# A change to a kernel

A Trainium2 kernel in Tile. Each change is traced through the code before it is run; then its result is given, and at the end why.

## The inputs

From the reference program:

~~~python
D_MODEL = 1024
BATCH = 1
SEQ = 256
DEPTH = 1
CTX_LEN = 256
GRID_W = 64
EPS = 1e-6
ATT_HEADS = 8
ATT_KV_HEADS = 2
ATT_GROUP = ATT_HEADS // ATT_KV_HEADS
HEAD_DIM = 128
ROPE_PAIRS_PER_AXIS = HEAD_DIM // 4
ROPE_THETA = 10000.0
Q_BLOCK = 128
GLA_HEADS = 4
GLA_DK = 64
GLA_DV = 128
GLA_RANK = 16
GLA_TAU = 16.0
GLA_CHUNK = 64
HY_WIDTH = 512
HY_ORDER = 2
HY_BANDS = 16
HY_EMB = 1 + 2 * HY_BANDS
HY_FFN = 64
HY_DECAY_SLOW = -math.log(1e-2) / 1.5
HY_DECAY_FAST = -math.log(1e-2) / 0.3
N_EXPERTS = 16
N_GROUPS = 4
EXPERTS_PER_GROUP = N_EXPERTS // N_GROUPS
TOP_K = 2
D_EXPERT = 512
N_BRANCH = 3
ATT_Q_W = ATT_HEADS * HEAD_DIM
ATT_KV_W = ATT_KV_HEADS * HEAD_DIM
GLA_K_W = GLA_HEADS * GLA_DK
GLA_V_W = GLA_HEADS * GLA_DV
KV_SPLITS = (ATT_KV_W, ATT_KV_W, GLA_K_W, GLA_V_W, 2 * GLA_RANK)
REST_SPLITS = (ATT_Q_W, GLA_K_W, GLA_V_W, 3 * HY_WIDTH, N_BRANCH * D_MODEL)
N_KV_COLS = sum(KV_SPLITS)
N_IN = N_KV_COLS + sum(REST_SPLITS)
DEPTH_2 = 2
PLE_DIM = 256
def setup_inputs(seed=0):
    out = dict(first_inputs(seed))
    for name, value in second_inputs(seed + 1).items():
        if name != "x":
            out[name + "_2"] = value
    return out
def setup_inputs(seed=0):
    import zlib
    import numpy as np
    out = dict(_drawn_inputs(seed))
    spreads = {}
    factors = {'q_norm_g': 8.0,
     'k_norm_g': 8.0,
     'gla_ba': 8.0,
     'gla_norm_g': 5.134,
     'hy_conv_b': 4.454,
     'hy_pos_b1': 8.0,
     'hy_sin_freq': 8.0,
     'hy_pos_b2': 5.719,
     'hy_decay': 2.85,
     'ab_q_norm_2': 8.0,
     'ab_kv_norm_2': 8.0,
     'c_subln_2': 8.0,
     'ffn_conv_b_2': 8.0}
    for name, (base, spread) in spreads.items():
        noise = np.random.default_rng([zlib.crc32(name.encode()), seed]).standard_normal(out[name].shape)
        drawn = base * np.exp(spread * noise) if base else spread * noise
        out[name] = jnp.asarray(drawn.astype(out[name].dtype))
    for name, factor in factors.items():
        out[name] = (out[name] * factor).astype(out[name].dtype)
    return out
~~~

## The kernel

This version passes the check below. Parts that the changes do not touch are left out, as marked.

~~~python
import math
from contextlib import ExitStack
import numpy as np
import concourse.bass as bass
import concourse.tile as tile
from concourse import mybir
F32 = mybir.dt.float32
F32R = mybir.dt.float32r
I32 = mybir.dt.int32
AF = mybir.ActivationFunctionType
OP = mybir.AluOpType
AX = mybir.AxisListType.X
PSUM = bass.MemoryType.PSUM
N = 256
D = 1024
CAP = 64
N_EXP = 16
ALPHA = 4 ** 0.25
LAMBDA_INIT = 0.8 - 0.6 * math.exp(-0.3)
FF = 2816
CGROUPS = {
    "base": "ident ones pick up ones16 slots prio invf_a invf_b",
# ... lines 23 to 29 left out
def shape_constants():
# ... lines 31 to 33 left out
    same = (s // 64) == (t // 64)
# ... lines 35 to 44 left out
    one["pick"] = np.tile(s % 32 == 0, (1, 128))
# ... lines 46 to 49 left out
    one["slots"] = np.tile(np.arange(64)[None, :] / 16, (128, 2))
    one["prio"] = np.tile((16 - np.arange(16))[None, :], (128, 1))
# ... lines 52 to 79 left out
    for nm, rot in (("invf_a", 16), ("invf_b", 32)):
        e = np.arange(0, rot, 2, dtype=f32) / f32(rot)
        one[nm] = np.tile((f32(1) / (f32(500000.0) ** e).astype(f32)).astype(f32)[None, :], (128, 1))
# ... lines 83 to 87 left out
    one["lnc"] = lnc.transpose(1, 0, 2).reshape(128, 512)
    cols, groups, at, n = {}, {}, [], 0
    for g, names in CGROUPS.items():
        start = n
        for k in names.split():
            v = np.asarray(one[k], dtype=f32)
            cols[k] = (g, slice(n - start, n - start + v.shape[1]))
            at.append(v)
            n += v.shape[1]
        groups[g] = slice(start, n)
    masks = np.stack([(s <= t) & same, (s >= t) & same]).astype(np.int32).transpose(1, 0, 2)
    return cols, groups, np.ascontiguousarray(np.concatenate(at, 1)), np.ascontiguousarray(masks.reshape(128, 256))
CCOLS, CSPAN, CDATA, CMASK = shape_constants()
def pack(w, kt, cols):
    k, m = w.shape
    v = w.reshape(k // (128 * kt), kt, 128, m // cols, cols)
    return np.ascontiguousarray(v.transpose(3, 0, 2, 1, 4)).reshape(-1, 128, kt * cols)
def feat(v):
    return np.ascontiguousarray(v.reshape(-1, 128).T)
def lay_out(I):
    out = {"cdata": CDATA, "cmask": CMASK}
    w_mod, w_in = I["w_mod"][0], I["w_in"][0]
    out["x"], out["ctx"] = I["x"][0], I["ctx"][0]
    out["mod1"] = np.ascontiguousarray(w_mod[:, :2048].reshape(8, 128, 2048))
    out["mod2"] = np.ascontiguousarray(w_mod[:, 2048:].reshape(8, 128, 2, 2048).transpose(2, 0, 1, 3)).reshape(16, 128, 2048)
    eo = np.concatenate([np.arange(0, 128, 2), np.arange(1, 128, 2)])
# ... lines 114 to 126 left out
    out["w_out"] = pack(I["w_out"][0], 2, 1024)
    wg, wu, wd = (I["moe_w_" + k][0] for k in ("gate", "up", "down"))
    out["moe_gu"] = np.concatenate([pack(np.concatenate([wg[e], wu[e]], 1), 2, 1024) for e in range(N_EXP)], 0)
    out["moe_down"] = np.concatenate([pack(wd[e], 2, 1024) for e in range(N_EXP)], 0)
    ab = I["ab_w_in_2"][0]
    out["ab_a"] = pack(ab[:, :1536], 4, 512)
# ... lines 133 to 172 left out
    out["norm2_g"] = I["norm2_g"]
    out["pos"] = I["positions_2"].reshape(2, 128).T
    for i in range(2):
        for k in ("ln_mix", "ln_ffn"):
            out[f"{k}_gb{i}"] = np.ascontiguousarray(np.concatenate([I[f"{k}_g_2"][i], I[f"{k}_b_2"][i]]))[None]
    return {k: np.ascontiguousarray(v) for k, v in out.items()}
PAR = [("c", 16), ("b_mod1", 16), ("norm1_g", 8), ("conv_w", 36), ("conv_b", 12), ("router_w", 128), ("subln", 1)]
for _i in range(2):
    PAR += [(f"fconv_w{_i}", 66), (f"fconv_b{_i}", 22)]
ROW_A = [("kg", 128), ("kgs", 128), ("qg", 128), ("qgs", 128)]
ROW_B = [("router_b", 16), ("ab_q_g", 384), ("ab_kv_g", 256)]
def offsets(spec):
    out, n = {}, 0
    for k, w in spec:
        out[k] = slice(n, n + w)
        n += w
    return out, n
PCOLS, NPAR = offsets(PAR)
ROWS = {"row_a": offsets(ROW_A), "row_b": offsets(ROW_B)}
def stream_order():
    o = []
    def add(name, lo, hi, kt, cols, cut="k"):
        for i in range(lo, hi):
            o.append((name, i, kt, cols, cut))
    add("mod1", 0, 8, 1, 2048, None)
    add("w_aq", 0, 4, 4, 512)
    add("w_kv", 0, 2, 4, 512)
# ... lines 200 to 203 left out
    for b in range(3):
        for j in range(4):
            add("w_brg", 4 * (2 - b) + j, 4 * (2 - b) + j + 1, 8, 256, "c")
            if b:
                add("mod2", m2, m2 + 1, 1, 2048, None)
                m2 += 1
            if b == 1 and j == 1:
                add("w_gog", 0, 2, 4, 512)
        if b == 0:
            add("w_hyu", 0, 6, 8, 256, "c")
            add("w_br_att", 0, 4, 8, 256, "c")
        else:
            for j in range(2):
                add("w_br_gla" if b == 1 else "w_br_hy", j, j + 1, 4, 512, "c")
                add("mod2", m2, m2 + 2, 1, 2048, None)
                m2 += 2
    add("w_out", 0, 4, 2, 1024, "c")
    for e in range(N_EXP + 1):
        if e < N_EXP:
            add("moe_gu", 4 * e, 4 * e + 4, 2, 1024, None)
        if e:
            add("moe_down", 2 * e - 2, 2 * e, 2, 1024, None)
    add("ab_c", 0, 4, 4, 336)
    add("ab_a", 0, 6, 4, 512)
    add("ab_q", 0, 2, 3, 384, "3")
    add("ab_kv", 0, 1, 2, 1024)
    add("ab_out", 0, 4, 2, 1024, "c")
    for i in range(2):
        if i:
            for n in range(4):
                add("c_qk", 2 * n, 2 * n + 2, 4, 512)
                add("c_v", n, n + 1, 8, 256)
            add("c_out", 0, 4, 2, 1024, "c")
        add(f"ple_proj{i}", 0, 1, 2, 1024)
        for j in range(11):
            add(f"ffn_gate{i}", j, j + 1, 8, 256, "c")
            add(f"ffn_up{i}", j, j + 1, 8, 256, "c")
            if j in range(1, 9):
                add(f"ffn_down{i}", j - 1, j, 2, 1024)
        add(f"ffn_down{i}", 8, 11, 2, 1024)
        add(f"ple_gate{i}", 0, 4, 4, 512)
    return o
BUFS = {"u8": 19, "u4": 8, "u2": 6, "u1": 3, "uh": 4, "us": 7}
RAW = {None: 3, "mod1": 8, "moe_gu": 9, "moe_down": 9}
PIECES = {"k": 2, "c": 2, "3": 3, "": 1}
AHEAD = {None: 3}
NEAR = 4
class Clocked:
    now = {"P": 0.0, "S": 0.0, "V": 0.0}
    there, last, table = {}, 0.0, None
    def __init__(self, engine, kind):
        self.engine, self.kind = engine, kind
    def __getattr__(self, name):
        f = getattr(self.engine, name)
        if "dma" in name:
            return f
        def call(*args, **kw):
            aps = [x for x in (*args, *kw.values()) if hasattr(x, "tensor") and hasattr(x, "shape")]
            k = self.kind
            n = math.prod(aps[0].shape[1:])
            if k == "P":
                fast = len(aps) > 2 and aps[2].dtype == F32R and n >= 256
                cost = n / 2400 * (1 if fast else 4)
            else:
                if "in_" in kw or len(aps) > 1:
                    n = max(n, math.prod(aps[1].shape[1:]))
                cost = 0.07 + n / 1000 + (0.18 if "accum_out" in kw else 0)
                if k == "S" and args[2] not in (Clocked.table, AF.Copy, AF.Identity, AF.Square, AF.Abs):
                    Clocked.table = args[2]
                    cost += 1.3
            t = Clocked.now[k]
            for x in aps[1:]:
                at, by = Clocked.there.get(x.tensor.name, (0, k))
                t = max(t, at + (0.0 if k == by == "P" else 0.13))
            t += cost
            Clocked.now[k] = t
# ... lines 280 to 284 left out
class Side:
    def __init__(self):
        self.jobs = []
    def add(self, gen):
        self.jobs.append([gen, max(Clocked.now["S"], Clocked.now["V"]) + 0.15])
        return gen
    def step(self):
        job = self.jobs[0]
        Clocked.last = 0.0
        wait = next(job[0], self)
        if wait is self:
            self.jobs.pop(0)
        elif wait:
            job[1] = Clocked.now["P"] + wait
        else:
            job[1] = Clocked.last + 0.15
    def tick(self):
        if self.jobs and Clocked.now["P"] >= self.jobs[0][1]:
            self.step()
    def finish(self, g):
        while any(j[0] is g for j in self.jobs):
            self.step()
def program(ctx, tc, A, out, dump=None):
    nc = tc.nc
    dump = dump or (lambda *a: None)
    ctx.enter_context(tc.manual_schedule())
    sb = ctx.enter_context(tc.tile_pool(name="sb", bufs=1))
    pp = ctx.enter_context(tc.tile_pool(name="pp", bufs=8, space=PSUM))
    V, S, G, P = nc.vector, nc.scalar, nc.gpsimd, nc.tensor
    V, S, P = Clocked(V, "V"), Clocked(S, "S"), Clocked(P, "P")
    Clocked.now.update(P=0.0, S=0.0, V=0.0)
    Clocked.there.clear()
    uid = [0]
    def T(shape, name, dt=F32, tag=None):
        n = 4
        for s in shape[1:]:
            n *= s
        if tag is None:
            for t, lim in (("us", 128), ("uh", 512), ("u1", 1024), ("u2", 2048), ("u4", 4096), ("u8", 8192)):
                if n <= lim:
                    tag = t
                    break
        uid[0] += 1
        t = sb.tile(list(shape), dt, tag=tag, bufs=BUFS.get(tag, 1), name=f"{name}{uid[0]}")
        return t
    def T2(shape, name):
        n = 4 * math.prod(shape[1:])
        if n > 4096:
            return T(shape, name + "H", F32R), T(shape, name + "L", F32R)
        t = T([shape[0], 2, *shape[1:]], name, F32R)
        return t[:, 0], t[:, 1]
    def PS(name="ps"):
        uid[0] += 1
        t = pp.tile([128, 512], F32, tag="ps", bufs=8, name=f"{name}{uid[0]}")
        return t
    def mm3(ps, aH, aL, bH, bL, start, stop):
        P.matmul(ps, aH, bH, start=start, stop=False)
        P.matmul(ps, aH, bL, start=False, stop=False)
        P.matmul(ps, aL, bH, start=False, stop=stop)
    def split(h, l, src):
        S.activation(h, src, AF.Copy)
        V.tensor_tensor(l, src, h, op=OP.subtract)
    def bcast(ap, cols):
        return bass.AP(tensor=ap.tensor, offset=ap.offset, ap=[[0, 128], [1, cols]])
    def rsqrt(v, n, tag="us"):
        y = T([128, n], "rs", tag=tag)
        a = T([128, n], "rsa", tag=tag)
        V.tensor_scalar(y.bitcast(I32), v.bitcast(I32), -0.5, 1597463007.0, op0=OP.mult, op1=OP.add)
        for _ in range(3):
            V.tensor_tensor(a, y, y, op=OP.mult)
            V.scalar_tensor_tensor(a, a, -0.5, v, op0=OP.mult, op1=OP.mult)
            V.scalar_tensor_tensor(y, a, 1.5, y, op0=OP.add, op1=OP.mult)
        return y
    def rsqrt1(v, eps):
        w, y, a = (T([128, 1], "rs") for _ in range(3))
        V.tensor_scalar(w, v, eps, -0.5, op0=OP.add, op1=OP.mult)
        V.tensor_scalar(y.bitcast(I32), w.bitcast(I32), -0.5, 519526879.0, op0=OP.mult, op1=OP.add)
        for _ in range(3):
            V.tensor_scalar(a, y, y, w, op0=OP.mult, op1=OP.mult)
            V.scalar_tensor_tensor(y, a, 1.5, y, op0=OP.add, op1=OP.mult)
        return y
    order = stream_order()
    pieces = [(i, u) for i, o in enumerate(order) for u in range(PIECES.get(o[4], 1))]
    raws, halves = {}, {}
    pos = {"raw": 0, "split": 0, "take": 0}
    def load(depth=None):
        at = order[pieces[min(pos["take"], len(pieces) - 1)][0]][0]
        while pos["raw"] < len(order) and len(raws) < (depth or RAW.get(at, RAW[None])):
            i = pos["raw"]
            name, b, kt, cols, _ = order[i]
            t = T([128, kt, cols], "raw", tag="u8")
            nc.sync.dma_start(t.rearrange("p k c -> p (k c)"), A[name][b])
            raws[i] = t
            pos["raw"] += 1
    def stream(depth=0):
        load()
        here = pieces[min(pos["take"], len(pieces) - 1)][0]
        depth = depth or AHEAD.get(order[here][0], AHEAD[None])
        while pos["split"] < len(pieces) and len(halves) <= depth:
            i, u = pieces[pos["split"]]
            if i > here + NEAR:
                break
            name, b, kt, cols, cut = order[i]
            if cut is not None:
                if i not in raws:
                    break
                w = raws[i]
                n = PIECES[cut]
                if cut in "k3":
                    w = w[:, u * (kt // n):(u + 1) * (kt // n)]
                elif cut == "c":
                    w = w[:, :, u * (cols // 2):(u + 1) * (cols // 2)]
                halves[i, u] = T2(list(w.shape), "w")
                split(*halves[i, u], w)
                if u == n - 1:
                    raws.pop(i)
                    load()
            pos["split"] += 1
    def take(name, b, u=0):
        i, v = pieces[pos["take"]]
        assert order[i][:2] == (name, b) and u == v, (order[i], v, name, b, u)
        stream()
        pos["take"] += 1
        return halves.pop((i, u)) if order[i][4] is not None else raws.pop(i)
    side = Side()
    def lin_tok(name, first, nk, xs, mts, cols, evac, sub=None, cut=2, hold=0, ready=None):
        ps = {m: PS() for m in mts}
        at, n, kept = 0, nk * cut, []
        def go(m, w, at, last):
            c = sub.get(m, cols) if sub else cols
            kt = w[0].shape[1]
            for k in range(kt):
                h, l = xs(at + k, m)
                mm3(ps[m][:, :c], h, l, w[0][:, k, :c], w[1][:, k, :c], at + k == 0, last and k == kt - 1)
            if last:
                evac(m, ps[m])
            side.tick()
        for i in range(n):
            w = take(name, first + i // cut, i % cut)
            if i == 0 and ready:
                ready(mts[0])
            for m in mts[:1] if i < hold else mts:
                go(m, w, at, i == n - 1)
            if i < hold:
                kept.append((w, at))
            at += w[0].shape[1]
            if i == min(hold, n) - 1:
                for m in mts[1:]:
                    if ready:
                        ready(m)
                    for w, a in kept:
                        go(m, w, a, i == n - 1 and a == kept[-1][1])
                kept = []
    def lin_two(name, xs, evac, ready):
        ps = {(n, m): PS() for n in range(2) for m in range(2)}
        for part in ((0, 1, 2, 3, 4, 5), (6, 7)):
            kept = []
            for m in range(2):
                for j, i in enumerate(part):
                    n, u = divmod(i, 4)
                    if m == 0:
                        kept.append(take(name, 2 * n + u // 2, u % 2))
                    if i == 0 and m:
                        ready()
                    w = kept[j]
# ... lines 450 to 454 left out
    def lin_feat(wh, wl, j, x, ps):
        kt = wh.shape[1]
        c = slice(j * 128, j * 128 + 128)
        for k in range(kt):
            h, l = x(k)
            mm3(ps, wh[:, k, c], wl[:, k, c], h, l, k == 0, k == kt - 1)
    def feat_block(name, b, x, per=1):
        for u in range(2):
            wh, wl = take(name, b, u)
            for j in range(per):
                g = u * per + j
                if g % 2 == 0:
                    ps = PS()
                lin_feat(wh, wl, j, x, ps[:, (g % 2) * 256:(g % 2) * 256 + 256])
                side.tick()
                if g % 2:
                    yield ps
    cg = {}
    def load_consts(g, eng):
        sp = CSPAN[g]
        t = T([128, sp.stop - sp.start], "c_" + g, tag="c_base" if g == "base" else None)
        eng.dma_start(t, A["cdata"][:, sp])
        cg[g] = t
    def C(name):
        g, sl = CCOLS[name]
        return cg[g][:, sl]
# ... lines 481 to 485 left out
    for name in ("x", "ctx"):
        t = T([128, 2, D], name)
        nc.sync.dma_start(t, A[name].rearrange("(m p) d -> p m d", p=128))
        xc.append(t)
    load_consts("fwd", S)
    rows = {}
    def load_row(name):
        cols, n = ROWS[name]
        t = T([128, n], name)
        S.dma_start(t, bcast(A[name], n))
        for k, c in cols.items():
            rows[k] = t[:, c]
# ... lines 498 to 500 left out
    def Pc(k):
        return par[:, PCOLS[k]]
    def Rc(k):
        return rows[k]
    st = {}
    def sin_of(dst, src, n, parts):
        k = T([parts, n], "sk")
        r = src
        magic = 12582912.0
        V.tensor_scalar(k, src, 1 / (2 * math.pi), magic, op0=OP.mult, op1=OP.add)
        V.tensor_scalar(k, k, magic, None, op0=OP.subtract)
        for part in turns():
            V.scalar_tensor_tensor(r, k, -part, r, op0=OP.mult, op1=OP.add)
        lim = 3.1415925
        V.tensor_scalar(r, r, lim, -lim, op0=OP.min, op1=OP.max)
        S.activation(dst, r, AF.Sin)
    def hy_filters():
# ... lines 518 to 531 left out
        for i, w in enumerate((w1, w2)):
            ps = PS()
            if i == 0:
                P.matmul(ps[:64, :256], w, zt[:33], start=True, stop=True)
            else:
                P.matmul(ps[:64, :256], w, hid, start=True, stop=True)
            a = T([64, 256], "ha")
# ... lines 539 to 571 left out
        ps = PS()
# ... lines 573 to 584 left out
        E_, O_ = [], []
# ... lines 586 to 618 left out
    def mod_rows(w, k, ps):
        for j in range(4):
            P.matmul(ps[32 * j:32 * j + 32], cs[:, k], w[:, 0, j * 512:j * 512 + 512], start=k == 0, stop=k == 7)
# ... lines 622 to 661 left out
    def modulated(s):
        ts = []
        for k2 in range(0, 10, 2):
            if k2 < 8:
                ts.append(T([128, 2, 256], "ht"))
                for a in range(2):
                    k = k2 + a
                    V.tensor_scalar(ts[-1][:, a], xnT[s][:, k], amod[:, k, s:s + 1], mods[:, k, s:s + 1], op0=OP.mult, op1=OP.add)
            if k2:
                split(hs[s][0][:, k2 - 2:k2], hs[s][1][:, k2 - 2:k2], ts[-2 if k2 < 8 else -1])
    modulated(0)
    def xs_lat_ctx(k, m):
        h, l = hs[m // 2]
        c = slice((m % 2) * 128, (m % 2) * 128 + 128)
        return h[:, k, c], l[:, k, c]
    def by_k(pair):
        return lambda k: (pair[0][:, k], pair[1][:, k])
    def xs_of(pair):
        def f(k, m):
            c = slice(m * 128, m * 128 + 128)
            return pair[0][:, k, c], pair[1][:, k, c]
        return f
# ... lines 684 to 699 left out
        def rms(src, nh):
            sq = T([128, nh, 128], "sq")
            V.tensor_tensor(sq, src, src, op=OP.mult)
            v = T([128, nh], "v")
            V.tensor_reduce(v, sq, axis=AX, op=OP.add)
            V.tensor_scalar(v, v, 1 / 128, 1e-6, op0=OP.mult, op1=OP.add)
            return rsqrt(v, nh)
        def rope(dst, src, w, m, nh):
            a, b = tabs[w]
            t = T([128, nh, 128], "rt")
            s4 = src.rearrange("p h (t d) -> p h t d", t=2)
            for h2 in range(2):
                V.tensor_tensor(t.rearrange("p h (t d) -> p h t d", t=2)[:, :, h2], s4[:, :, 1 - h2],
                                b[:, m, h2 * 64:h2 * 64 + 64].unsqueeze(1).to_broadcast([128, nh, 64]), op=OP.mult)
            V.tensor_tensor(dst, src, a[:, m].unsqueeze(1).to_broadcast([128, nh, 128]), op=OP.mult)
            V.tensor_tensor(dst, dst, t, op=OP.add)
# ... lines 716 to 755 left out
        def scores(h):
            qH, qL = qT[h // 2]
            for m in range(2):
                banks[h, m] = ps = PS()
                c = slice(m * 128, m * 128 + 128)
                mm3(ps, qH[:, h % 2, c], qL[:, h % 2, c], kTH[:, h // 4], kTL[:, h // 4], True, True)
        def soft(h):
            nb = []
            for m in range(2):
                nb.append(T([128, 1], "nb"))
                V.tensor_reduce(nb[m], banks[h, m], axis=AX, op=OP.max)
                V.tensor_scalar(nb[m], nb[m], rq[m][:, h:h + 1], -1.0, op0=OP.mult, op1=OP.mult)
            for m in range(2):
                e, sm = T([128, 512], "e"), T([128, 1], "sm")
                S.activation(e, banks.pop((h, m)), AF.Exp, bias=nb[m], scale=rq[m][:, h:h + 1], accum_out=sm)
                probs[h, m] = e, sm
        def norm(h):
            for m in range(2):
                e, sm = probs[h, m]
                V.reciprocal(sm, sm)
                V.tensor_scalar(e, e, sm, None, op0=OP.mult)
        def turn(h):
            pt = pts[h] = T([128, 4, 2, 128], "pT")
            for m in range(2):
                ps = PS()
                e, _ = probs.pop((h, m))
                for k in range(4):
                    P.transpose(ps[:, k * 128:k * 128 + 128], e[:, k * 128:k * 128 + 128], ident)
                S.activation(pt[:, :, m], ps.rearrange("p (k t) -> p k t", k=4), AF.Copy)
        def weigh(h):
            ps = PS()
            pt = pts.pop(h).rearrange("p k m t -> p k (m t)")
            g = slice(256 + (h // 4) * 128, 384 + (h // 4) * 128)
            for k in range(4):
                P.matmul(ps[:, :256], kv[:, k, g], pt[:, k], start=k == 0, stop=k == 3)
            if h % 2 == 0:
                pair = T2([128, 2, 256], "ya")
                ya.extend((pair[0][:, a], pair[1][:, a]) for a in range(2))
            split(*ya[h], ps[:, :256])
# ... lines 795 to 813 left out
    def ev_gkq(m, ps):
        if m < 2:
            S.activation(gkq[:, m], ps, AF.Copy)
        else:
            S.activation(cgk[:, m - 2], ps[:, :256], AF.Copy)
# ... lines 819 to 824 left out
    ps = PS()
# ... lines 826 to 829 left out
    def gla():
# ... lines 831 to 866 left out
        ps = PS()
# ... lines 868 to 889 left out
        def add_o(h, rows, i, p, lhs, rhs, stop):
            P.matmul(po[h][rows, (2 * i + p) * 128:(2 * i + p) * 128 + 128], lhs, rhs, start=first[h], stop=stop)
            first[h] = False
        def direction(d):
            w = "fb"[d]
            for i in ((0, 1), (1, 0))[d]:
# ... lines 896 to 916 left out
                def added(r):
                    ps = PS()
                    q = slice(r * 64, r * 64 + 64)
                    for p in range(2):
                        v = slice(p * 256, p * 256 + 256)
                        P.matmul(ps[:, v], ke[q, p * 128:p * 128 + 128], gv[q, i, v], start=True, stop=True)
                    return ps
# ... lines 924 to 934 left out
                for n, r in enumerate(order):
                    old = states[d]
                    if adds is not None:
                        new = states[d] = T([128, 2, 256], "S")
                        for p in range(2):
                            V.scalar_tensor_tensor(new[:, p], old[:, p], dec[:, i, 2 * d + p, r:r + 1],
                                                   adds[:, p * 256:p * 256 + 256], op0=OP.mult, op1=OP.add)
                        adds = added(order[1]) if n == 0 and i == order[0] else None
                    yield
                    if n == 0:
# ... lines 945 to 948 left out
                    for p in range(2):
                        for h in range(2):
                            q = slice(h * 64, h * 64 + 64)
                            add_o(h, t, i, p, qT[q, p, t], old[q, p, h * 128:h * 128 + 128], i == 1 - d and n + p == 2)
        both = [direction(0), direction(1)]
        while both:
            both = [g for g in both if next(g, g) is not g]
            yield
        while "gog" not in st:
            yield
        gog = st["gog"]
# ... lines 960 to 988 left out
    def gate_cols():
        gog = T([128, 2, 512], "gog")
        lin_tok("w_gog", 0, 2, xs_of(hs[0]), range(2), 512, lambda m, ps: S.activation(gog[:, m], ps, AF.Copy))
        st["gog"] = gog
# ... lines 993 to 1007 left out
    def hyena():
        while "uc" not in st:
            yield
        load_consts("fwd", S)
# ... lines 1012 to 1029 left out
        for o in range(2):
            YH, YL = T2([128, 4, 512], "Y")
# ... lines 1032 to 1052 left out
            if o == 0:
# ... lines 1054 to 1062 left out
                yield
            else:
                yH, yL = T2([128, 4, 256], "yh")
                st["yhy"] = (yH, yL)
# ... lines 1067 to 1097 left out
    def mod_spread():
        if "bm" in st and not acc2:
            r = st.pop("bm")
            ps = [PS() for _ in range(4)]
            for j in range(4):
                P.matmul(ps[j], C("pick")[32 * j:32 * j + 32], r[32 * j:32 * j + 32], start=True, stop=True)
            for q in range(2):
                t = T([128, D], "mod2")
                for n in range(2):
                    S.activation(t[:, n * 512:n * 512 + 512], ps[2 * q + n], AF.Copy)
                mod2.append(t)
    msum = mH = mL = None
    n_mod = 0
    for b, br in ((2, "att"), (1, "gla"), (0, "hy")):
        g = T([128, 8, 256], "gate")
        for j in range(4):
# ... lines 1114 to 1118 left out
            side.tick()
            if br == "gla" and j == 1:
                gate_cols()
        S.activation(g, g, AF.Sigmoid)
# ... lines 1123 to 1125 left out
        y = st["y" + br]
        ys = y.__getitem__ if br == "att" else by_k(y)
        if br == "hy":
            mH, mL = T2([128, 8, 256], "m")
        per = 2 if br == "att" else 4
        for i in range(8 // per):
            for j, ps in enumerate(feat_block("w_br_" + br, i, ys, per // 2)):
# ... lines 1133 to 1147 left out
    def lin_sq(name, xs, evac, before=()):
        ps = {(m, n): PS() for m in range(2) for n in range(2)}
        kept = []
        def go(m, n, q, w):
            for k in range(2):
                h, l = xs(2 * q + k, m)
                mm3(ps[m, n], h, l, w[0][:, k], w[1][:, k], q + k == 0, q + k == 4)
            side.tick()
        for q in range(4):
            if q in before:
                before[q]()
            if q == 2 and "prepare" in st:
                st.pop("prepare")()
            for n in range(2):
                w = (n, q, take(name, q, n))
                go(0, *w)
                if q > 0:
                    kept.append(w)
                else:
                    go(1, *w)
        evac(0, [ps[0, n] for n in range(2)])
        for w in kept:
            go(1, *w)
        evac(1, [ps[1, n] for n in range(2)])
    load_row("row_b")
    posi = T([128, 2], "posi", I32)
    S.dma_start(posi, A["pos"])
    lp = T([128, 256], "lamv")
    S.dma_start(lp, bcast(A["lam"], 256))
    g2n = T([128, D], "g2n")
    S.dma_start(g2n, bcast(A["norm2_g"], D))
    def spread():
        mod_spread()
        V.scalar_tensor_tensor(mod2[2], mod2[2], 1.0, g2n, op0=OP.add, op1=OP.mult)
    x1 = T([128, 2, D], "x1")
    xt = T([128, 2, D], "x")
    S.dma_start(xt, A["x"].rearrange("(m p) d -> p m d", p=128))
    h2H, h2L = T2([128, 2, D], "h2")
    h2T = T([128, 8, 256], "h2T")
    h2s = {}
    def ev_out(m, ps):
        gate1, shift2, scale2, _ = mod2
        for n in range(2):
            c = slice(n * 512, n * 512 + 512)
            V.tensor_tensor(x1[:, m, c], ps[n], gate1[:, c], op=OP.mult)
            V.tensor_tensor(x1[:, m, c], x1[:, m, c], xt[:, m, c], op=OP.add)
        ss = T([128, 1], "ss2")
        j = T([128, D], "junk2")
        S.activation(j, x1[:, m], AF.Square, accum_out=ss)
        V.tensor_scalar(ss, ss, 1 / D, 1e-6, op0=OP.mult, op1=OP.add)
        r = rsqrt(ss, 1)
        h = T([128, D], "h2")
        V.scalar_tensor_tensor(h, x1[:, m], r, scale2, op0=OP.mult, op1=OP.mult)
        V.tensor_tensor(h, h, shift2, op=OP.add)
        h2s[m] = h
    lin_sq("w_out", xs_of((mH, mL)), ev_out, {1: spread})
    gate2 = mod2[3]
    load(RAW["moe_gu"])
    dump("x1", x1)
    psr = PS()
    rw = Pc("router_w").rearrange("p (k e) -> p k e", k=8)
    for m in range(2):
        c = slice(m * 128, m * 128 + 128)
        for k4 in range(2):
            ps = PS()
            for k in range(4):
                P.transpose(ps[:, k * 128:k * 128 + 128], h2s[m][:, (4 * k4 + k) * 128:(4 * k4 + k) * 128 + 128], ident)
            S.activation(h2T[:, 4 * k4:4 * k4 + 4, c], ps.rearrange("p (k t) -> p k t", k=4), AF.Copy)
        for k in range(8):
            P.matmul(psr[:, m * 16:m * 16 + 16], h2T[:, k, c], rw[:, k], start=m + k == 0, stop=m == 1 and k == 7)
    E3 = [128, 2, N_EXP]
    def R(shape, name):
        return T(shape, name, tag="us")
    sc = R(E3, "scores")
    S.activation(sc.rearrange("p m e -> p (m e)"), psr[:, :32], AF.Tanh, scale=0.5)
    for m in range(2):
        S.activation(h2H[:, m], h2s[m], AF.Copy)
    V.tensor_scalar(sc, sc, 0.5, 0.5, op0=OP.mult, op1=OP.add)
    sel = R(E3, "sel")
    V.tensor_tensor(sel, sc, Rc("router_b").unsqueeze(1).to_broadcast(E3), op=OP.add)
    s4 = sel.rearrange("p m (g e) -> p (m g) e", e=4)
    pr = T([128, 8, 6], "pair")
    V.tensor_tensor(pr[:, :, 0:3], s4[:, :, 0:3], s4[:, :, 1:4], op=OP.add)
    V.tensor_tensor(pr[:, :, 3:5], s4[:, :, 0:2], s4[:, :, 2:4], op=OP.add)
    V.tensor_tensor(pr[:, :, 5:6], s4[:, :, 0:1], s4[:, :, 3:4], op=OP.add)
    gs = R([128, 8], "gs")
    V.tensor_reduce(gs, pr, axis=AX, op=OP.max)
    def first_max(v, n, prio):
        shape = [128, 2, n]
        mx = R([128, 2], "fm")
        V.tensor_reduce(mx, v, axis=AX, op=OP.max)
        p = R(shape, "fp")
        V.tensor_tensor(p, v, mx.unsqueeze(2).to_broadcast(shape), op=OP.is_equal)
        V.tensor_tensor(p, p, prio.unsqueeze(1).to_broadcast(shape), op=OP.mult)
        V.tensor_reduce(mx, p, axis=AX, op=OP.max)
        V.tensor_tensor(p, p, mx.unsqueeze(2).to_broadcast(shape), op=OP.is_equal)
        return p
# ... lines 1245 to 1248 left out
    V.tensor_tensor(sel, sel, ing, op=OP.mult)
    V.tensor_scalar(ing, ing, big, -big, op0=OP.mult, op1=OP.add)
    V.tensor_tensor(sel, sel, ing, op=OP.add)
    oh1 = first_max(sel, N_EXP, C("prio"))
    V.scalar_tensor_tensor(sel, oh1, -big, sel, op0=OP.mult, op1=OP.add)
    oh2 = first_max(sel, N_EXP, C("prio"))
    mask, gates = R(E3, "mask"), R(E3, "gates")
    V.tensor_tensor(mask, oh1, oh2, op=OP.add)
    V.tensor_tensor(gates, mask, sc, op=OP.mult)
    den = R([128, 2], "den")
    V.tensor_reduce(den, gates, axis=AX, op=OP.add)
    V.reciprocal(den, den)
    V.tensor_tensor(gates, gates, den.unsqueeze(2).to_broadcast(E3), op=OP.mult)
    dump("gates", gates)
    ps = PS()
    P.matmul(ps[:, 0:16], C("up"), mask[:, 0], start=True, stop=True)
    P.matmul(ps[:, 16:32], C("up"), mask[:, 1], start=True, stop=False)
    P.matmul(ps[:, 16:32], C("ones16"), mask[:, 0], start=False, stop=True)
    P.matmul(ps[:, 32:48], C("ones"), mask[:, 0], start=True, stop=False)
    P.matmul(ps[:, 32:48], C("ones"), mask[:, 1], start=False, stop=True)
    rank = R(E3, "rank")
    V.tensor_copy(rank.rearrange("p m e -> p (m e)"), ps[:, :32])
    most = R([128, 1], "most")
    V.tensor_reduce(most, ps[:, 32:48], axis=AX, op=OP.max)
    most_i = T([128, 1], "mosti", I32, tag="us")
    V.tensor_copy(most_i, most)
    for m in range(2):
        V.tensor_tensor(h2L[:, m], h2s[m], h2H[:, m], op=OP.subtract)
    full = nc.values_load(most_i[0:1, 0:1], min_val=0, max_val=N)
    with tc.If(full > CAP):
        fw = [T([128, 2, 1024], "full") for _ in range(3)]
        gu = {(q, m): PS("full") for q in range(2) for m in range(2)}
        fps = [PS("full") for _ in range(2)]
        hfs, hts = ([T([128, 512], "full") for _ in range(2)] for _ in range(2))
        turn = [0]
        for e in range(N_EXP):
            def fetch(k, i):
                t = fw[turn[0] % 3]
                turn[0] += 1
                nc.sync.dma_start(t.rearrange("p k c -> p (k c)"), A["moe_" + k][i])
                return t
            for i in range(4):
                w = fetch("gu", 4 * e + i)
                for k in range(2):
                    for m in range(2):
                        for q in range(2):
                            P.matmul(gu[q, m], h2T[:, 2 * i + k, m * 128:m * 128 + 128], w[:, k, q * 512:q * 512 + 512],
                                     start=i + k == 0, stop=i + k == 4)
            for m in range(2):
                hf, ht, ps = hfs[m], hts[m], fps[m]
                S.activation(hf, gu[0, m], AF.Silu)
                V.tensor_tensor(hf, hf, gu[1, m], op=OP.mult)
                V.tensor_scalar(hf, hf, gates[:, m, e:e + 1], None, op0=OP.mult)
                for k in range(4):
                    P.transpose(ps[:, k * 128:k * 128 + 128], hf[:, k * 128:k * 128 + 128], ident)
                S.activation(ht, ps, AF.Copy)
            ws = [fetch("down", 2 * e + i) for i in range(2)]
            for n in range(2):
                for m in range(2):
                    ps = fps[m]
                    for k in range(4):
                        P.matmul(ps, hts[m][:, k * 128:k * 128 + 128], ws[k // 2][:, k % 2, n * 512:n * 512 + 512], start=k == 0, stop=k == 3)
                    o = x1[:, m, n * 512:n * 512 + 512]
                    V.tensor_tensor(hfs[m], ps, gate2[:, n * 512:n * 512 + 512], op=OP.mult)
                    V.tensor_tensor(o, o, hfs[m], op=OP.add)
    keep = R([128, 1], "keep")
    V.tensor_scalar(keep, most, float(CAP), None, op0=OP.is_le)
    V.tensor_scalar(gates, gates, keep, None, op0=OP.mult)
    pa = [[PS("pa") for _ in range(2)] for _ in range(2)]
    for m in range(2):
        for n in range(2):
            P.matmul(pa[m][n], ident, x1[:, m, n * 512:n * 512 + 512], start=True, stop=False)
    g2 = T([128, 512], "g2")
    for n in range(2):
        S.activation(g2[n * 64:n * 64 + 64], gate2[n * 64:n * 64 + 64, n * 512:n * 512 + 512], AF.Copy)
    grouped = {}
    def gather(e):
        dp = T([128, 2, 2, 2, 64], "dp", F32R)
        for m in range(2):
            for a in range(2):
                V.tensor_scalar(dp[:, m, a].rearrange("p d s -> p (d s)"), C("slots"), rank[:, m, e + a:e + a + 1],
                                mask[:, m, e + a:e + a + 1], op0=OP.is_equal, op1=OP.mult)
        yield
        xg = T([128, 8, 2, 64], "xg")
        for kq in range(2):
            ps = PS()
            for k in range(4):
                c = slice((kq * 4 + k) * 128, (kq * 4 + k) * 128 + 128)
                for m in range(2):
                    for w, src in enumerate((h2H, h2L)):
                        P.matmul(ps[:, k * 128:k * 128 + 128], src[:, m, c], dp[:, m, :, 0], start=m + w == 0, stop=m + w == 2)
            V.tensor_copy(xg[:, kq * 4:kq * 4 + 4], ps.rearrange("p (k a s) -> p k a s", k=4, a=2))
            yield
        ps = PS()
# ... lines 1343 to 1348 left out
        ps = PS()
# ... lines 1350 to 1367 left out
        V.tensor_scalar(k, k, magic, None, op0=OP.subtract)
# ... lines 1369 to 1384 left out
    V.tensor_reduce(l2, pr, axis=AX, op=OP.add)
# ... lines 1386 to 1390 left out
    def gate_up(e, i, ps):
        w = take("moe_gu", 4 * e + i)
        for k in range(2):
            x = grouped[e][0][:, 2 * i + k]
            for a, q in enumerate((low, high)):
                P.matmul(ps[q], x, w[:, k, a * 512:a * 512 + 512], start=i + k == 0, stop=i + k == 4)
        if i == 3:
            t = T([128, 512], "gu")
            S.activation(t, ps, AF.Copy)
            gated[e] = t
    def hidden(e):
        t = gated.pop(e)
        ps = PS()
        for f in range(4):
            P.transpose(ps[:, f * 128:f * 128 + 128], t[:, f * 128:f * 128 + 128], ident)
        p4 = ps.rearrange("p (f w s) -> p f w s", f=4, w=2)
        hid = T([128, 4, 64], "hid")
        S.activation(hid, p4[:, :, 0], AF.Silu)
        V.tensor_tensor(hid, hid, p4[:, :, 1], op=OP.mult)
        hids[e] = hid
    def down(e):
        hid = hids.pop(e)
        _, back, gsl = grouped.pop(e)
        ps = PS()
        for i in range(2):
            w = take("moe_down", 2 * e + i)
            for k in range(2):
                for a, q in enumerate((low, high)):
# ... lines 1419 to 1421 left out
        V.scalar_tensor_tensor(y, ps, gsl, g2, op0=OP.mult, op1=OP.mult)
        split(yH, yL, y)
        done[e] = (yH, yL, back)
    def combine(e):
        yH, yL, back = done.pop(e)
        for m in range(2):
            for w, y in enumerate((yH, yL)):
                for n, q in enumerate((low, high)):
                    P.matmul(pa[m][n], back[q, m * 128:m * 128 + 128], y[q], start=False, stop=e == N_EXP - 1 and w == 1)
    side.finish(side.add(gather(0)))
    for e in range(N_EXP + 1):
        if e < N_EXP:
            if e % 2 == 0 and e + 2 < N_EXP:
                nxt = side.add(gather(e + 2))
            ps = PS()
            for i in range(4):
                gate_up(e, i, ps)
                if i == 0 and e > 1:
                    combine(e - 2)
                if i == 1 and e:
                    hidden(e - 1)
                if i > 1:
                    side.tick()
            if e % 2 and e + 1 < N_EXP:
                side.finish(nxt)
        else:
            combine(e - 2)
            hidden(e - 1)
        if e:
            down(e - 1)
    combine(N_EXP - 1)
    x = T([128, 2, D], "x2")
    def sum_x(m):
        for n in range(2):
            c = slice(n * 512, n * 512 + 512)
            if n:
                V.tensor_copy(x[:, m, c], pa[m][n])
            else:
                S.activation(x[:, m, c], pa[m][n], AF.Copy)
    def feat_tile(hl, src, m, nk):
        c = slice(m * 128, m * 128 + 128)
        for k4 in range(0, nk, 4):
            w = min(4, nk - k4)
            ps = PS()
            for a in range(w):
                P.transpose(ps[:, a * 128:a * 128 + 128], src[:, m, (k4 + a) * 128:(k4 + a) * 128 + 128], ident)
            v = ps[:, :w * 128].rearrange("p (a t) -> p a t", a=w)
            split(hl[0][:, k4:k4 + w, c], hl[1][:, k4:k4 + w, c], v)
    def to_feat(src, nk):
        hl = T2([128, nk, 256], "x")
        for m in range(2):
            feat_tile(hl, src, m, nk)
        return hl
    def rope2(v, w, m, nh):
        c2, s2 = rot[w]
        n = c2.shape[3]
        t = T([128, nh, 2, n], "rp", tag="u1")
        v4 = v.rearrange("p h (t n) -> p h t n", t=2)
        for a in range(2):
            V.tensor_tensor(t[:, :, a], v4[:, :, 1 - a], s2[:, m, a].unsqueeze(1).to_broadcast([128, nh, n]), op=OP.mult)
        V.tensor_tensor(v, v, c2[:, m].rearrange("p t n -> p (t n)").unsqueeze(1).to_broadcast([128, nh, 2 * n]), op=OP.mult)
        V.tensor_tensor(v4, v4, t, op=OP.add)
    def soft(ps, scale, e, nb, sm, add=None):
        p2 = ps.rearrange("p (m t) -> p m t", m=2)
        if add is not None:
            V.scalar_tensor_tensor(e, p2, scale, add, op0=OP.mult, op1=OP.add)
            p2, scale = e, 1.0
        V.tensor_reduce(nb, p2, axis=AX, op=OP.max)
        V.tensor_scalar(nb, nb, -scale, None, op0=OP.mult)
        for m in range(2):
            S.activation(e[:, m], p2[:, m], AF.Exp, bias=nb[:, m:m + 1], scale=scale, accum_out=sm[:, m:m + 1])
    def diagonal(r):
        n = r.shape[1]
        d = T([128, n, 128], "diag", tag="u1")
        V.reciprocal(r, r)
        for m in range(n):
            V.tensor_scalar(d[:, m], ident, r[:, m:m + 1], None, op0=OP.mult)
        return d
    def score_pair(get, p):
        banks = [PS(), PS()]
        for m in range(2):
            c = slice(m * 128, m * 128 + 128)
            for a in range(2):
                qh, ql, kh, kl = get(2 * p + a)
                mm3(banks[a][:, m * 256:m * 256 + 256], qh[:, c], ql[:, c], kh, kl, True, True)
        return banks
    def turn_head(e, d=None):
        t = T([128, 2, 256], "pp", tag="u4")
        ps = PS()
        for m in range(2):
            for k in range(2):
                o, i = ps[:, (k * 2 + m) * 128:(k * 2 + m) * 128 + 128], e[:, m, k * 128:k * 128 + 128]
                if d is None:
                    P.transpose(o, i, ident)
                else:
                    P.matmul(o, i, d[:, m], start=True, stop=True)
        S.activation(t, ps.rearrange("p (k t) -> p k t", k=2), AF.Copy)
        return t
    def pair_attention(get, scale, add, v, y, base):
        probs, pts = {}, {}
        yH, yL = y
        def weigh(p):
            ps = PS()
            for k in range(2):
                for a in range(2):
                    c = slice(p * 128 + a * 64, p * 128 + a * 64 + 64)
                    P.matmul(ps[a * 64:a * 64 + 64, :256], v[:, k, c], pts[2 * p + a][:, k], start=k == 0, stop=k == 1)
            split(yH[:, base + p], yL[:, base + p], ps[:, :256])
        for p in range(6):
# ... lines 1531 to 1533 left out
            if p < 4:
                banks = score_pair(get, p)
            if p > 1:
                weigh(p - 2)
# ... lines 1538 to 1547 left out
    def load_p(i):
        pt = T([128, 2, 256], "pt")
        S.dma_start(pt, A[f"p{i}"].rearrange("(k p) t -> p k t", p=128))
        hl = T2([128, 2, 256], "p")
        split(*hl, pt)
        return hl
    def ple_proj(i, p):
        o = T([128, 2, D], "pq")
        ws = [take(f"ple_proj{i}", 0, k) for k in range(2)]
        for m in range(2):
            for n in range(2):
                ps = PS("pq")
                for k in range(2):
                    h, l = xs_of(p)(k, m)
                    c = slice(n * 512, n * 512 + 512)
                    mm3(ps, h, l, ws[k][0][:, 0, c], ws[k][1][:, 0, c], k == 0, k == 1)
                S.activation(o[:, m, n * 512:n * 512 + 512], ps, AF.Copy)
        return o
# ... lines 1566 to 1571 left out
        def ready(m):
            sum_x(m)
            feat_tile(xf, x, m, 8)
# ... lines 1575 to 1591 left out
        def ev_qk(n, m, ps):
            S.activation(qk[n][:, m], ps, AF.Copy)
            rope2(qk[n][:, m].rearrange("p (h d) -> p h d", h=8)[:, :, :16], "a", m, 8)
# ... lines 1595 to 1604 left out
        def get_a(h):
            q = slice((h % 2) * 64, (h % 2) * 64 + 64)
            return qT[0][q, h // 2], qT[1][q, h // 2], kT[0][q, h // 2], kT[1][q, h // 2]
# ... lines 1608 to 1614 left out
        ps = {(m, n): PS() for m in range(2) for n in range(2)}
# ... lines 1616 to 1647 left out
    def mixer_c(x, evac):
# ... lines 1649 to 1651 left out
        def attention(n, qk, vc):
            def get(j):
                h, q = j // 2, slice((j % 2) * 64, (j % 2) * 64 + 64)
                return qk[0][q, h], qk[1][q, h], qk[0][q, 2 + h], qk[1][q, 2 + h]
# ... lines 1656 to 1696 left out
        def ready(m):
            feat_tile(xf, x, m, 8)
# ... lines 1699 to 1715 left out
        def prepare():
            st["gb"] = gb = T([128, 2, D], "gb")
            nc.sync.dma_start(gb.rearrange("p a d -> p (a d)"), bcast(A[f"{kind}_gb{i}"], 2 * D))
        def evac(m, ps):
            gb = st["gb"]
            bs = T([128, 2, 6], "bs")
            for n, c in enumerate(halves):
                V.scalar_tensor_tensor(v[:, m, c], x[:, m, c], ALPHA, ps[n], op0=OP.mult, op1=OP.add)
                V.bn_stats(bs[:, n], v[:, m, c])
            mv = T([128, 2], "mv")
            V.bn_aggr(mv, bs)
            r = rsqrt1(mv[:, 1:2], 1e-5)
            for c in halves:
                V.scalar_tensor_tensor(v[:, m, c], v[:, m, c], mv[:, 0:1], gb[:, 0, c], op0=OP.subtract, op1=OP.mult)
                V.scalar_tensor_tensor(v[:, m, c], v[:, m, c], r, gb[:, 1, c], op0=OP.mult, op1=OP.add)
        f = []
        def feats(m):
            if not m:
                f.extend(T2([128, 8, 256], "x"))
            feat_tile(f, v, m, 8)
# ... lines 1736 to 1741 left out
    def ffn(i, xf, evac):
        pd = [[PS("pd") for _ in range(2)] for _ in range(2)]
        fw = Pc(f"fconv_w{i}").rearrange("p (j c) -> p j c", j=3)
        fb = Pc(f"fconv_b{i}")
        hid, ws = {}, {}
        def down(j, m, k):
            hH, hL = hid[j]
            if (j, k) not in ws:
                ws[j, k] = take(f"ffn_down{i}", j, k)
            wh, wl = ws[j, k]
            c = slice(m * 128, m * 128 + 128)
            for n in range(2):
                v = slice(n * 512, n * 512 + 512)
                mm3(pd[m][n], hH[:, k, c], hL[:, k, c], wh[:, 0, v], wl[:, 0, v], j == 0 and k == 0, j == 10 and k == 1)
            if m:
                ws.pop((j, k))
# ... lines 1758 to 1788 left out
        def evac(m, n, ps):
            c = slice(n * 512, n * 512 + 512)
            s = T([128, 512], "sig")
            S.activation(s, ps, AF.Sigmoid)
            V.tensor_tensor(s, s, pq[:, m, c], op=OP.mult)
            V.tensor_tensor(x[:, m, c], x[:, m, c], s, op=OP.add)
            if i == 1:
                nc.sync.dma_start(out[0, m * 128:m * 128 + 128, c], x[:, m, c])
        lin_two(f"ple_gate{i}", xs_of(xf), evac, lambda: feats(1))
        dump(f"xp{i}", x)
def turns():
    c1 = 6.28125
    c2 = float((np.float32(2 * math.pi - c1).view(np.uint32) & np.uint32(0xFFFFF000)).view(np.float32))
    return c1, c2, 2 * math.pi - c1 - c2
def build(nc, arrays, dump_outs=None):
    A = {k: nc.dram_tensor("in_" + k, a.shape, mybir.dt.from_np(a.dtype), kind="ExternalInput").ap() for k, a in arrays.items()}
    out = nc.dram_tensor("out_0_dram", (1, N, D), F32, kind="ExternalOutput").ap()
    with tile.TileContext(nc) as tc, ExitStack() as ctx:
        program(ctx, tc, A, out, dump_outs(nc) if dump_outs else None)
def kernel(**inputs):
    import concourse.bacc as bacc
    from concourse.bass_utils import run_bass_kernel_spmd
    arrays = lay_out({k: np.asarray(v) for k, v in inputs.items()})
    nc = bacc.Bacc("TRN2", target_bir_lowering=False, num_devices=1)
    build(nc, arrays)
    r = run_bass_kernel_spmd(nc, [{"in_" + k: v for k, v in arrays.items()}], core_ids=[0])
    return r.results[0]["out_0_dram"]
~~~

## The check

Each version is built for the chip and then run in the instruction-level simulator with its race detector on. The run must end, and the outputs must be finite and agree with the reference within bounds. A version can fail by a data race, a semaphore race, a deadlock, NaN or inf, wrong values, a read of memory that it has not written, or a refusal by the build. The simulator fills memory that was never written with NaN and refuses most reads of bytes that still belong to an earlier tile. Tile gives a tile its slot at its first write; tiles of one tag take their slots in the order in which the code first writes them, while other ready work may be reordered; a deadlock over slots is found when the kernel is built. The race detector takes semaphore waits and drains, with what follows from them, as order. Queue order serves between TensorE's matmuls and transposes, except in the row-tile case below; on another engine it does not order a compute instruction's write after an earlier compute instruction's read, whatever the distance. It also counts as data races, when nothing orders them, two engines on one PSUM bank and 32-partition quadrant, reads included; two matmuls from different row tiles of one tiling mode into one bank and quadrant; and two Pool instructions in which different Q7 cores both read or both write the same 16 partitions, the cores being counted from each operand's start partition. A wait on an engine's compute instruction covers its earlier compute instructions. Most reads of SBUF or PSUM bytes last written under another tensor's name are refused, padding included.

## Change 1, to the kernel above

~~~diff
--- before.py
+++ after.py
@@ -244,7 +244,7 @@
         add(f"ple_gate{i}", 0, 4, 4, 512)
     return o
 BUFS = {"u8": 19, "u4": 8, "u2": 6, "u1": 3, "uh": 4, "us": 7}
-RAW = {None: 3, "mod1": 8, "moe_gu": 9, "moe_down": 9}
+RAW = {None: 3, "mod1": 8, "moe_gu": 16, "moe_down": 16}
 PIECES = {"k": 2, "c": 2, "3": 3, "": 1}
 AHEAD = {None: 3}
 NEAR = 4
@@ -1276,7 +1276,7 @@
         V.tensor_tensor(h2L[:, m], h2s[m], h2H[:, m], op=OP.subtract)
     full = nc.values_load(most_i[0:1, 0:1], min_val=0, max_val=N)
     with tc.If(full > CAP):
-        fw = [T([128, 2, 1024], "full") for _ in range(3)]
+        fw = [T([128, 1024], "full") for _ in range(3)]
         gu = {(q, m): PS("full") for q in range(2) for m in range(2)}
         fps = [PS("full") for _ in range(2)]
         hfs, hts = ([T([128, 512], "full") for _ in range(2)] for _ in range(2))
@@ -1285,15 +1285,13 @@
             def fetch(k, i):
                 t = fw[turn[0] % 3]
                 turn[0] += 1
-                nc.sync.dma_start(t.rearrange("p k c -> p (k c)"), A["moe_" + k][i])
+                nc.sync.dma_start(t, A["moe_" + k][i // 2, :, i % 2 * 1024:i % 2 * 1024 + 1024])
                 return t
-            for i in range(4):
-                w = fetch("gu", 4 * e + i)
-                for k in range(2):
-                    for m in range(2):
-                        for q in range(2):
-                            P.matmul(gu[q, m], h2T[:, 2 * i + k, m * 128:m * 128 + 128], w[:, k, q * 512:q * 512 + 512],
-                                     start=i + k == 0, stop=i + k == 4)
+            for k in range(8):
+                w = fetch("gu", 8 * e + k)
+                for m in range(2):
+                    for q in range(2):
+                        P.matmul(gu[q, m], h2T[:, k, m * 128:m * 128 + 128], w[:, q * 512:q * 512 + 512], start=k == 0, stop=k == 7)
             for m in range(2):
                 hf, ht, ps = hfs[m], hts[m], fps[m]
                 S.activation(hf, gu[0, m], AF.Silu)
@@ -1302,14 +1300,15 @@
                 for k in range(4):
                     P.transpose(ps[:, k * 128:k * 128 + 128], hf[:, k * 128:k * 128 + 128], ident)
                 S.activation(ht, ps, AF.Copy)
-            ws = [fetch("down", 2 * e + i) for i in range(2)]
-            for n in range(2):
+            for k in range(4):
+                w = fetch("down", 4 * e + k)
                 for m in range(2):
-                    ps = fps[m]
-                    for k in range(4):
-                        P.matmul(ps, hts[m][:, k * 128:k * 128 + 128], ws[k // 2][:, k % 2, n * 512:n * 512 + 512], start=k == 0, stop=k == 3)
+                    for n in range(2):
+                        P.matmul(gu[n, m], hts[m][:, k * 128:k * 128 + 128], w[:, n * 512:n * 512 + 512], start=k == 0, stop=k == 3)
+            for m in range(2):
+                for n in range(2):
                     o = x1[:, m, n * 512:n * 512 + 512]
-                    V.tensor_tensor(hfs[m], ps, gate2[:, n * 512:n * 512 + 512], op=OP.mult)
+                    V.tensor_tensor(hfs[m], gu[n, m], gate2[:, n * 512:n * 512 + 512], op=OP.mult)
                     V.tensor_tensor(o, o, hfs[m], op=OP.add)
     keep = R([128, 1], "keep")
     V.tensor_scalar(keep, most, float(CAP), None, op0=OP.is_le)
~~~

### Trace

1. The diff, hunk by hunk.
- Hunk 1: `RAW["moe_gu"]` and `RAW["moe_down"]` go from 9 to 16. This sets how many `raw` tiles of tag `u8` (19 slots) `load` keeps untaken.
- Hunk 2: `fw` becomes three `[128, 1024]` fp32 tiles. That is 4096 bytes, so `T` picks tag `u4` (8 slots) in place of `u8`.
- Hunk 3: `fetch` loads half a packed block, `A[..][i // 2, :, i % 2 * 1024 : +1024]`. The gate/up loop runs `k` over 0..7 into PSUM `gu[q, m]`.
- Hunk 4: the down projection fetches four half blocks and accumulates into `gu[n, m]` in place of `fps[m]`. The epilogue reads `gu[n, m]`.

2. Indices of `fetch`. `moe_gu` is `pack(.., 2, 1024)` of a 1024×1024 matrix per expert: 4 blocks of `[128, 2048]`, 64 in all, each laid out as `(k c)`. For e=0, k=0 the fetch reads block 0, columns 0:1024. For k=1 it reads block 0, columns 1024:2048. For e=7, k=5, i=61 gives block 30 (=4·7+2), upper half, contraction tile 5, which matches `h2T[:, 5]`. For e=15, k=7, i=127 gives block 63, upper half, inside the tensor. `moe_down` has 2 blocks per expert, 32 in all. For e=15, k=3, i=63 gives block 31, upper half. The old `ws[k // 2][:, k % 2]` named the same data.

3. PSUM reuse in the `If`. Can the down matmuls overwrite `gu` before it is consumed? `gu[0, m]` is read by `S.activation(hf, gu[0, m], AF.Silu)` and `gu[1, m]` by `V.tensor_tensor(hf, hf, gu[1, m], ...)`. The down matmul reads `hts[m]`, which comes from the transposes of `hf`, so both reads precede it through data dependencies. Each of the four groups owns a whole `[128, 512]` tile, and `start=k == 0` opens it. The Trainium skill, page "PSUM — Partial Sum Buffer", states that the first matmul of a group clears the written-bits of its own bank only, so the four interleaved groups do not disturb each other. The next expert's `start` on `gu` follows the epilogue's VectorE reads as a tracked write after read on the same tile. The PSUM count stays at 4 + 2 tiles. All operands are fp32, with SBUF in and PSUM out.

4. `fw` rotation. There are 12 fetches per expert, `turn[0] % 3`. Each fetched tile is read by four matmuls that the code issues before the next fetch, so no tile is overwritten while a later read of its old data is pending. Each DMA fills the whole `[128, 1024]` tile before its first read.

5. `u4` slots at the `If`. The live tiles are `h2s[0]` and `h2s[1]` (`T([128, D], "h2")`, 4096 bytes, last read at `h2L` just before the `If`), and `gate2 = mod2[3]`. `row_b` is 656·4 = 2624 bytes, so `u4`, and the rope gains in it are needed later. `mod2[0..2]` and `junk2` finish in `ev_out`, and `g2n` before it in `spread`. Three `fw` tiles bring the count to 5, or 7 if the `h2s` pair is counted. `lp` is 1024 bytes and goes to `u1`. On the printed lines this fits in 8.

6. `u8` slots at `load(RAW["moe_gu"])`, which comes right after `lin_sq("w_out", ...)`. The condition is `len(raws) < depth`, and `moe_gu` entries have `cut=None`, so they leave `raws` only in `take`, which first happens in `gate_up` after the `If`. Sixteen raw tiles are therefore held across routing and the `If`. The other `u8` tiles around this point are as follows.
- `x1`, `[128, 2, D]`, 8192 bytes. It is read by the `pa` matmuls after the `If`.
- `h2H` and `h2L`. `T2` has n = 8192 > 4096, so it makes two separate `u8` tiles, both read in every `gather`.
- `h2T`, `[128, 8, 256]`, 8192 bytes. It is read by the router and inside the `If`.
- `xt`, `mH` and `mL` are finished once `lin_sq` ends. The `w_out` halves (`[128, 2, 512]` pairs, 8192 bytes) are finished too.

The passing code needed 9 raws + `x1`, `h2H`, `h2L`, `h2T` + 3 `fw` = 16 of 19. The new code needs 16 raws + 4 = 20.

7. Does the order of first writes relieve this? Slots are given at first write, and tiles of one tag are first written in code order. `x1` is written in `ev_out`, before the load. Then come the 16 raw DMAs. Some of them, up to the earlier depth, may already have been issued in `stream` by the last `take("w_out", ...)`: that call runs `stream()` before `pos["take"] += 1`, so `at` is still `w_out` and the depth is 3. After `load(16)` the count is `x1` + 16 = 17. `h2T` is first written at `S.activation(h2T[:, 4 * k4:...], ...)`, giving 18. `h2H` is first written at `S.activation(h2H[:, m], h2s[m], AF.Copy)`, giving 19. `h2L` is first written at `V.tensor_tensor(h2L[:, m], h2s[m], h2H[:, m], op=OP.subtract)` and needs a twentieth slot.

8. Can any of the 19 be released before `h2L` is written?
- A raw tile is released after the `gate_up` matmuls that read it. Those use `grouped[e][0]`, the `xg` that `gather` builds from `for w, src in enumerate((h2H, h2L))`, so they depend on `h2L`.
- `h2H` is read by the `h2L` instruction itself.
- `h2T` is last read inside the `If`, and `x1` is last read after it by `P.matmul(pa[m][n], ident, x1[...])`.

The last case offers a possible way out if the `h2L` write were moved past the `If`: `h2T` would then free a slot, and the count would return to 19. The `If` has no first write of a `u8` tile any more, because `fw` moved to `u4`, so tag order alone would allow it. Against that stand the code position and the VectorE queue. The `h2L` write precedes `nc.values_load` and `tc.If`, the program runs under `tc.manual_schedule()`, and the `If` body is scheduled as a discrete unit with VectorE instructions of its own. With `h2L` kept before the block, VectorE waits for a slot whose release needs the block, and the block needs VectorE. That is a cycle.

9. The expert loop. `stream` calls `load()` with depth 16 on each `take`. `h2H`, `h2L` and 16 raws make 18 once `x1` and `h2T` are gone. A tile just taken is still being read while `load` refills, and those reads do not depend on the refill, so the DMA only waits. `xg` and `dp` (8·2·64·4 = 4096 and 2·2·2·64·4 = 2048 bytes) are not `u8`. One slot of margin remains on the printed lines.

10. Parts of `gather`, `down`, `hyena` and the constant loads are left out. Any long-lived `u8` tile there would only add to the count in step 7.

11. Weighing. The rewritten `If` body is correct in indices, flags and ordering (steps 2 to 5). The `u8` tag is asked for 20 live tiles against `BUFS["u8"] = 19` at the `h2L` write (step 7). Every holder is released either through `h2L` or through the `If` that follows it (step 8). The only escape is a deferral of the `h2L` write past the `If`, which the code order speaks against. The forecast is a deadlock over slots, found when the kernel is built.

Verdict before the run: it deadlocks (chance of passing: 27 in 100).

### Result

The version deadlocked.

~~~text
DeadlockException: Deadlock detected!
Tile h2L595_3910 (needed by I-4218, InstTensorTensor from kernel.py::283) is waiting for a slot of tag 'u8' of pool 'sb' (bufs=19); all of that tag's slots are held by h2H594_3909, h2T596_3911, raw601_3916, raw610_3963, raw613_3983, raw624_4091, raw625_4093, raw626_4095, raw627_4097, raw628_4099, raw629_4101, raw630_4103, raw631_4105, raw632_4107, raw633_4109, raw634_4111, raw635_4113, raw636_4115, x1592_3906.
If the tiles on a line above must be live at the same time, raise bufs= for their tag or give some of them another tag.
  line 1812, in kernel: build(nc, arrays)
  line 1805, in build: with tile.TileContext(nc) as tc, ExitStack() as ctx:
~~~

## Trying a fix

Step 7 found this fault: `h2L595` waits for `u8` with `bufs=19`, held by sixteen `raw` tiles, `x1592`, `h2T596` and `h2H594`. The line `RAW` with 16 set it off. A repair must free one slot there, and keep the prefetch of `moe_down` from crowding `x2` and `xf` after the experts.

~~~diff
--- before.py
+++ after.py
@@ -245,5 +245,5 @@
     return o
 BUFS = {"u8": 19, "u4": 8, "u2": 6, "u1": 3, "uh": 4, "us": 7}
-RAW = {None: 3, "mod1": 8, "moe_gu": 16, "moe_down": 16}
+RAW = {None: 3, "mod1": 8, "moe_gu": 15, "moe_down": 9}
 PIECES = {"k": 2, "c": 2, "3": 3, "": 1}
 AHEAD = {None: 3}
~~~

Fifteen raws with `x1`, `h2T`, `h2H` and `h2L` make exactly 19. At the last `moe_down` take a depth of 15 would leave 14 later raws and four `ab_c` halves; `x2` and the two `xf` tiles would make 21. With 9 there, ten later raws are loaded by the last `moe_gu` take, two are split away, and eight remain, as in the passing kernel. The risk is a `u8` tile in left-out expert lines, or `u4` at the `If`. Chance of passing: 85 in 100.

The patched version passed the check.

The run confirms that 15 raws, `x1`, `h2T`, `h2H` and `h2L` fit in 19 slots; on a chip the patched version was not run. The patch cures the shortage. It gives up the sixteenth raw and the refill beyond nine at `moe_down` takes. That depth 15 would fail there is not proven: no run tested 15 for both, and the two `xf` tiles rest on a left-out allocation.

## Why change 1 failed

The deciding rule comes from the message and the code: tiles of one tag that must be live together have to fit in its `bufs`. Before the change, depth 9 gave 13 tiles of `u8` at the `h2L` write and 16 with the three `fw`, against 19 slots.

On a chip. The build stops while the instructions are being ordered, so no program exists and nothing reaches a chip.

On a chip. The build stops while the instructions are being ordered, so no program exists and nothing reaches a chip.

The trace in hindsight. Step 7 decided it, and its count of 19 with `h2L` as the twentieth holds. Step 8 is false in one point: four of the 16 raws are `moe_down` blocks, taken in `down` and not read by `gate_up`; they still depend on `h2L` through `hid`, so its conclusion holds. Step 9's margin of one slot is false late in the loop: `load` at depth 16 reaches the `ab_c` and `ab_a` entries, and `stream` splits `ab_c` blocks into pairs of 5376 bytes, also of tag `u8`, which the step did not count. At the last `moe_down` take, 16 raws and four such halves are asked for, which is 20. Step 5 speaks of rope gains in `row_b`, but `ROW_B` lists only `router_b`, `ab_q_g` and `ab_kv_g`; its slot count is not affected. The result settles the doubt of step 8: the `h2L` write was not deferred past the `If`. The pass of the patched version shows that the rewritten `If` body builds. The printed text does not show whether the check's inputs make `full > CAP` true, so whether its values were tested is open. The pass also shows that `u4` and the rest of `u8` suffice at depths 15 and 9. Step 9's margin at depth 16 was never run.

To carry over. When a prefetch depth is raised, list every tile of that tag live from the prefetch to the first consumer, in order of first write, and compare the count with `bufs`. One tile over deadlocks if the holders are released only by work behind the waiting write. Count again where the prefetch runs on into the next phase.
